# A change to a kernel

A Trainium2 kernel in Tile. Each change is traced through the code before it is run; then its result is given, and at the end why.

## The inputs

From the reference program:

~~~python
D_MODEL = 1024
BATCH = 1
SEQ = 256
DEPTH = 2
N_EVEN = (DEPTH + 1) // 2
N_ODD = DEPTH // 2
D_PLE = 256
EPS = 1e-6
CONV_GROUPS = 8
CONV_GROUP_DIM = 64
CONV_DIM = CONV_GROUPS * CONV_GROUP_DIM
CONV_WIDTH = 3
GMLP_HEADS = 8
GMLP_HEAD_DIM = 64
GMLP_DIM = GMLP_HEADS * GMLP_HEAD_DIM
GMLP_CHUNK = 128
EVEN_IN = 3 * CONV_DIM + 2 * GMLP_DIM
EVEN_MIX = CONV_DIM + GMLP_DIM
MLA_HEADS = 8
MLA_NOPE = 64
MLA_ROPE = 32
MLA_V = 64
MLA_QK = MLA_NOPE + MLA_ROPE
Q_LORA = 384
KV_LORA = 256
ROPE_THETA = 10000.0
ATTN_BLOCK = 128
MLSTM_HEADS = 4
MLSTM_QK = 64
MLSTM_V = 128
MLSTM_CHUNK = 64
ODD_IN = Q_LORA + KV_LORA + MLA_ROPE + 2 * MLSTM_HEADS * MLSTM_QK + 2 * MLSTM_HEADS * MLSTM_V + 2 * MLSTM_HEADS
ODD_MIX = MLA_HEADS * MLA_V + MLSTM_HEADS * MLSTM_V
D_FF = -(-8 * D_MODEL // (3 * 256)) * 256
DEPTH_2 = 1
N_MIXERS = 4
CONV_WIDTH_2 = 31
HGRN_EXPAND = 128
HGRN_HEADS = D_MODEL // HGRN_EXPAND
HGRN_CHUNK = 64
POOL_WINDOWS = (2, 4, 8, 16)
SB_HEADS = 16
def setup_inputs(seed=0):
    out = dict(first_inputs(seed))
    for name, value in second_inputs(seed + 1).items():
        if name != "x":
            out[name + "_2"] = value
    return out
def setup_inputs(seed=0):
    import zlib
    import numpy as np
    out = dict(_drawn_inputs(seed))
    spreads = {}
    factors = {'g_ple': 4.353,
     'ev_g_v': 3.758,
     'od_g_qa': 8.0,
     'od_g_kva': 8.0,
     'od_g_q': 8.0,
     'od_g_k': 8.0,
     'od_g_mh': 4.839,
     'ada_b_2': 5.266,
     'norm_mix_g_2': 8.0,
     'norm_ffn_g_2': 5.127,
     'conv_b_in_2': 8.0,
     'conv_b_dw_2': 8.0,
     'conv_ln_g_2': 8.0,
     'conv_ln_b_2': 8.0,
     'moe_b_rg_2': 8.0,
     'moe_b_re_2': 22.256}
    for name, (base, spread) in spreads.items():
        noise = np.random.default_rng([zlib.crc32(name.encode()), seed]).standard_normal(out[name].shape)
        drawn = base * np.exp(spread * noise) if base else spread * noise
        out[name] = __import__('jax').numpy.asarray(drawn.astype(out[name].dtype))
    for name, factor in factors.items():
        out[name] = (out[name] * factor).astype(out[name].dtype)
    return out
~~~

## The kernel

This version passes the check below. Parts that the changes do not touch are left out, as marked.

~~~python
import math
from contextlib import ExitStack
import concourse.bass as bass
import concourse.tile as tile
from concourse import mybir
from concourse._compat import with_exitstack
F32 = mybir.dt.float32
F32R = mybir.dt.float32r
BF16 = mybir.dt.bfloat16
I32 = mybir.dt.int32
AF = mybir.ActivationFunctionType
ALU = mybir.AluOpType
# ... lines 13 to 15 left out
D = 1024
# ... lines 17 to 19 left out
NEXP = 32
# ... lines 21 to 28 left out
def kernel_body(ctx, tc, A, out, stop=None):
    nc = tc.nc
    V, S, T, G, SP = nc.vector, nc.scalar, nc.tensor, nc.gpsimd, nc.sync
    ctx.enter_context(tc.manual_schedule())
    RING, SPLIT, EARLY, NEXT, WRING = SLOT_PLAN
    SLOTS = RING + SPLIT + EARLY + NEXT + WRING
    const = ctx.enter_context(tc.tile_pool(name="const", bufs=1))
    stats = ctx.enter_context(tc.tile_pool(name="stats", bufs=2))
    xp = ctx.enter_context(tc.tile_pool(name="xp", bufs=1))
    ring = ctx.enter_context(tc.tile_pool(name="ring", bufs=RING))
# ... lines 39 to 47 left out
    def act(o, i, f, scale=1.0, bias=0.0, accum_out=None):
        if accum_out is None:
            return S.activation(o, i, f, bias=bias, scale=scale)
        return S.activation(o, i, f, bias=bias, scale=scale, accum_out=accum_out)
    def tt(o, a, b, op, e=None):
        return (e or V).tensor_tensor(o, a, b, op=op)
    def ts(o, a, s1, s2, op0, op1=None, e=None):
        if op1 is None:
            return (e or V).tensor_scalar(o, a, s1, None, op0=op0)
        return (e or V).tensor_scalar(o, a, s1, s2, op0=op0, op1=op1)
    def stt(o, a, s, b, op0, op1, accum_out=None):
        if accum_out is None:
            return V.scalar_tensor_tensor(o, a, s, b, op0=op0, op1=op1)
        return V.scalar_tensor_tensor(o, a, s, b, op0=op0, op1=op1, accum_out=accum_out)
    def red(o, i, op):
        return V.tensor_reduce(o, i, op=op, axis=AX.X)
    MUL, ADD, SUB, MAX, MIN = ALU.mult, ALU.add, ALU.subtract, ALU.max, ALU.min
# ... lines 65 to 84 left out
        T.matmul(o, lhsT, rhs, start=start, stop=stop_)
# ... lines 86 to 94 left out
    def warm(n):
        if n:
            pt = psum("aux")
            for _ in range(n):
                T.matmul(pt, ones_b, ones_b[:, 0:1].to_broadcast([128, 512]), start=True, stop=True)
# ... lines 100 to 121 left out
    def prep(pieces=1, ahead=RING):
# ... lines 123 to 126 left out
        if k0 == 0:
            while len(raws) < min(i + ahead, len(seq)):
                load(pieces)
            if i in EARLY_AT:
                preload(1 + EARLY_AT.index(i))
# ... lines 132 to 140 left out
        act(hi[:, :f], src, AF.Copy)
# ... lines 142 to 157 left out
    X = xp.tile([128, 2, D], F32, name="X")
# ... lines 159 to 162 left out
    V.memset(ones_b, 1.0)
    ident = const.tile([128, 128], F32, name="ident")
    G.memset(ident, 1.0)
    G.affine_select(out=ident, in_=ident, pattern=[[1, 128]], compare_op=ALU.is_equal, fill=0.0,
                    base=0, channel_multiplier=-1)
    mhalf = const.tile([128, 8], F32, name="mhalf")
    G.memset(mhalf, -0.5)
# ... lines 170 to 172 left out
    G.memset(upper, 1.0)
    G.affine_select(out=upper, in_=upper, pattern=[[1, 128]], compare_op=ALU.is_ge, fill=0.0,
                    base=0, channel_multiplier=-1)
    supper_b = dconst.tile([128, 128], BF16, name="supper_b")
    G.memset(supper_b, 1.0)
    G.affine_select(out=supper_b, in_=supper_b, pattern=[[1, 128]], compare_op=ALU.is_gt, fill=0.0,
                    base=0, channel_multiplier=-1)
    ones = const.tile([128, 128], F32, name="ones")
    G.memset(ones, 1.0)
# ... lines 182 to 196 left out
    def t512(name, pool, bufs=2):
        return pool.tile([128, 512], F32, name=name, tag=name, bufs=bufs)
    x0T = {}
    for h in range(2):
        for g in range(2):
            x0T[h, g] = t512("cs" if h == 0 else "bs", l0).rearrange("p (k t) -> p k t", k=4)
# ... lines 203 to 205 left out
    def power(o, i, n):
        G.tensor_tensor(o, i, mhalf[:, :n], op=ALU.pow)
    def norm_stat(h, want_half=False, e=None):
        ss = stats.tile([128, 2], F32, name="ss", tag=f"ss{h}")
        pt = psum("aux")
        for c in range(2):
            act(pt, X[:, h, c * 512:(c + 1) * 512], AF.Square, scale=D ** -0.5,
                accum_out=ss[:, c:c + 1])
        ms = stats.tile([128, 1], F32, name="ms", tag=f"ms{h}")
        if e is None:
            stt(ms, ss[:, 0:1], EPS, ss[:, 1:2], ADD, ADD)
        else:
            tt(ms, ss[:, 0:1], ss[:, 1:2], ADD, e=e)
# ... lines 219 to 221 left out
        if want_half:
            tt(rs[:, 1:2], rs[:, 0:1], mhalf[:, 0:1], MUL, e=G)
        rstd[h] = rs
    def affine(dst, src, g, sc, bi=None):
        for i in range(4):
            k = 4 * g + i
            act(dst[:, i, :], src[:, i, :], AF.Identity, scale=sc[:, k:k + 1],
                bias=0.0 if bi is None else bi[:, k:k + 1])
    def x_split(h, g, gcol, src, bi=None):
        xf = small.tile([128, 4, 128], F32, name="xf", tag="xf")
        affine(xf, src, g, vc[:, gcol:gcol + 8] if isinstance(gcol, int) else gcol, bi)
        sl = slice(4 * g, 4 * g + 4)
        V.tensor_copy(xTh[:, h, sl, :], xf)
        tt(xTl[:, h, sl, :], xf, xTh[:, h, sl, :].bitcast(F32), SUB)
# ... lines 236 to 241 left out
    def diag_rstd(h):
        dg = small.tile([128, 128], F32, name="dg", tag=f"dg{h}", bufs=1)
        ts(dg, ident, rstd[h][:, 0:1], None, MUL, e=G)
# ... lines 245 to 256 left out
    def half_chunk(pt, n, h, blocks, x_of=xw, k0s=(0, 4), nks=(4, 4), first=True, last=True):
        for bi, w in enumerate(blocks):
            for kk in range(nks[bi]):
                hi, lo = w(kk)
                mm3(pt[:, :n], x_of(h, k0s[bi] + kk), (hi[:, :n], lo[:, :n]),
                    first and bi == 0 and kk == 0,
                    last and bi == len(blocks) - 1 and kk == nks[bi] - 1)
    def dense(n, evac, by_half=False):
# ... lines 265 to 274 left out
        for bi in range(2):
            b = nxt()
            for h in range(2):
                half_chunk(pts[h], n, h, [b], k0s=(4 * bi,), first=bi == 0, last=bi == 1)
                if bi == 1:
                    evac(h, pts[h][:, :n])
    def split_t(dst_hi, dst_lo, tp):
        act(dst_hi, tp, AF.Copy)
        tt(dst_lo, tp, dst_hi.bitcast(F32), SUB)
    def resid(h, n, pt):
        sl = X[:, h, n * 512:(n + 1) * 512]
        tt(sl, sl, pt, ADD)
    def x0_load(h, g):
        SP.dma_start(x0T[h, g], A["xT"][:, h, 4 * g:4 * g + 4, :])
    def x0_split(h, k):
        src, gk = x0T[h, k // 4][:, k % 4, :], vc[:, col["g_mix"] + k:col["g_mix"] + k + 1]
        act(xTh[:, h, k, :], src, AF.Copy, scale=gk)
        stt(xTl[:, h, k, :], src, gk, xTh[:, h, k, :].bitcast(F32), MUL, SUB)
    act(stats.tile([128, 1], F32, name="first", bufs=1), mhalf[:, 0:1], AF.Copy)
# ... lines 294 to 302 left out
    for k in range(4):
# ... lines 304 to 309 left out
        act(hi, src, AF.Copy)
# ... lines 311 to 330 left out
    def rope_tables():
        lp = mid
        posf = lp.tile([128, 2], F32, name="posf", bufs=1)
        V.tensor_copy(posf, pos_i)
        invf = lp.tile([128, 16], F32, name="invf", bufs=1)
        for j in range(16):
            V.memset(invf[:, j:j + 1], float(bass_f32(10000.0 ** (-2.0 * j / 32))))
# ... lines 338 to 340 left out
        for q, shift in enumerate((0.25, 0.0)):
# ... lines 342 to 353 left out
            for h in range(2):
                for w_, gn in enumerate((row("gq_pe"), row("gk_pe"))):
                    V_dst = rope[:, h, w_, q]
                    if q == 0:
                        tt(V_dst, gn.rearrange("p (a f) -> p a f", a=2),
                           kk[:, h:h + 1, :].to_broadcast([128, 2, 16]), MUL)
# ... lines 360 to 365 left out
    tt(wsT, wsT, upper[:, None, :].to_broadcast([128, 8, 128]), MUL, e=G)
    ada_pool, crow = [None], [None, False]
    def ada_load(q):
        while background and background[0][0] <= q - 3:
            background.pop(0)[1]()
        raw = ada_pool[0].tile([128, D], F32, name="ada", tag="ada", bufs=3)
# ... lines 372 to 377 left out
        ada_next.append((q, lambda: stt(raw, raw, 1.0, crow[0], MUL, MUL, accum_out=modc[:, q:q + 1])))
# ... lines 379 to 382 left out
    def ada_rows():
# ... lines 384 to 386 left out
        act(rows_, pt[0:48, 0:128], AF.Copy)
        G.dma_start(ada_row, rows_)
# ... lines 389 to 393 left out
    cs = [None, None]
# ... lines 395 to 397 left out
    V.memset(zcT[:, :, 0:2], 0.0)
    cv = mx.tile([128, 4, 256], F32, name="cv")
    def ev_v(h, pt):
        v_ = t512("gv", mx)
        act(v_, pt, AF.Gelu_apprx_tanh, scale=rstd[h][:, 0:1])
        sq = t512("sq", mx, 1)
        act(sq, v_, AF.Square)
        st = small.tile([128, 8], F32, name="st8", tag=f"st8{h}")
        red(st, sq.rearrange("p (a d) -> p a d", a=8), ADD)
# ... lines 407 to 411 left out
        fill(TG["v"][h], lambda: tt(v8, v8, r8[:, :, None].to_broadcast([128, 8, 64]), MUL))
    def ev_u(h, pt):
        u_ = t512("gu", mx)
        act(u_, pt, AF.Gelu_apprx_tanh, scale=rstd[h][:, 0:1])
        gu[h] = u_
    yb = [None, None]
    def spatial(h):
# ... lines 419 to 425 left out
        tt(m_.rearrange("p (a d) -> p a d", a=8), m_.rearrange("p (a d) -> p a d", a=8),
           vc[:, b0:b0 + 8][:, :, None].to_broadcast([128, 8, 64]), ADD)
# ... lines 428 to 430 left out
        t_ = psum("tp").rearrange("p (k t) -> p k t", k=4)
# ... lines 432 to 434 left out
    def ev_c(h, pt):
        cs[h] = t512("cs", mx)
        act(cs[h], pt, AF.Identity, scale=rstd[h][:, 0:1])
    def ev_x(h, pt):
        zc[h] = cs[h]
        stt(zc[h], pt, rstd[h][:, 0:1], cs[h], MUL, MUL)
        def tr():
# ... lines 442 to 444 left out
            act(zcT[:, :, 2 + 128 * h:130 + 128 * h], t_, AF.Copy)
# ... lines 446 to 453 left out
    def ev_b(h, pt):
        bs[h] = t512("bs", mx)
        act(bs[h], pt, AF.Identity, scale=rstd[h][:, 0:1])
        def tr():
# ... lines 458 to 462 left out
            act(yTh[:, h, 0:4, :], ya, AF.Copy)
# ... lines 464 to 476 left out
    def out_proj(korder, gcol, yw, want_half=False):
        pts = {}
        for n in range(2):
            b = nxt()
            for h in range(2):
                pts[n, h] = psum("mm")
                half_chunk(pts[n, h], 512, h, [b], x_of=yw, k0s=(korder[0],), nks=(4,), last=False)
        b2 = [nxt(True), nxt(True)]
        flush()
        for h in range(2):
            for n in range(2):
                half_chunk(pts[n, h], 512, h, [b2[n]], x_of=yw, k0s=(korder[1],), nks=(4,), first=False)
# ... lines 489 to 492 left out
    def ffn_ple(l, end, mid=None):
# ... lines 494 to 496 left out
        crow[:] = ap_.tile([128, D], F32, name="crow"), False
        G.dma_start(crow[0], row_bcast(A["c"], D))
# ... lines 499 to 502 left out
        at = {}
# ... lines 504 to 508 left out
        def ev_gate(h, pt):
            n = pt.shape[1]
            at[h] = t512("at", ap_, 3)
            act(at[h][:, :n], pt, AF.Silu, scale=rstd[h][:, 0:1])
# ... lines 513 to 535 left out
        for n in range(2):
            pts = [psum("mm"), psum("mm")]
            for bi in range(4):
                b = nxt()
                for h in range(2):
                    half_chunk(pts[h], 512, h, [b], x_of=aw, k0s=(DOWN_K[bi][0],), nks=(DOWN_K[bi][1],),
                               first=bi == 0, last=False)
            b2 = [nxt(True), nxt(True)]
            for h in range(2):
                half_chunk(pts[h], 512, h, b2, x_of=aw, k0s=(DOWN_K[4][0], DOWN_K[5][0]), nks=(4, 4),
                           first=False)
# ... lines 547 to 550 left out
        ppt = ap_.tile([128, 2, D], F32, name="pp", tag="aTl")
# ... lines 552 to 555 left out
        for n in range(2):
            for h in range(2):
# ... lines 558 to 561 left out
                act(pp[h][:, n * 512:(n + 1) * 512], pt, AF.Copy, scale=-0.5)
        hold.clear()
        flush()
        for n in range(2):
            def ev_ple(h, pt, n=n):
                tg = t512("at", ap_, 3)
                act(tg, pt, AF.Tanh, scale=rstd[h][:, 1:2])
                stt(tg, tg, -1.0, pp[h][:, n * 512:(n + 1) * 512], ADD, MUL)
                sl = X[:, h, n * 512:(n + 1) * 512]
                tt(sl, sl, tg, ADD)
                if n == 1:
                    end(h)
# ... lines 574 to 587 left out
    G.memset(cmask, 0.0)
    G.affine_select(out=cmask[:, 128:], in_=cmask[:, 128:], pattern=[[-1, 128]], compare_op=ALU.is_ge,
# ... lines 590 to 593 left out
    def mixer1():
# ... lines 595 to 598 left out
        G.dma_start(gmh, row_bcast(A["g_mh"], 512))
        def tile_of(tag, bufs):
            return lambda name, shape=(128, 512), dt=F32: mp.tile(list(shape), dt, name=name, tag=tag or name, bufs=bufs)
        own, lat, zt, sqt = tile_of(None, 1), tile_of("lat", 6), tile_of("zt", 4), tile_of("sq", 1)
# ... lines 603 to 615 left out
        def sumsq(o, i, n):
            act(sqt("sqj", (128, 512))[:, :n], i, AF.Square, accum_out=o)
        def lat_t(h, src, n, gcol, dh, dl):
# ... lines 619 to 622 left out
            for i in range(n):
                act(xf[:, i, :], t_[:, i, :], AF.Identity, scale=vc[:, gcol + i:gcol + i + 1])
            V.tensor_copy(dh, xf[:, :n, :])
            tt(dl, xf[:, :n, :], dh.bitcast(F32), SUB)
        def ev_a(h, pt):
            za[h] = zt(f"za{h}")
            act(za[h][:, :296], pt, AF.Identity, scale=rstd[h][:, 0:1])
# ... lines 630 to 636 left out
        def rope_apply(o, src, w_, h, nh):
            def b(q, i=None):
                t_ = rope[:, h, w_, q]
                if i is None:
                    return t_.rearrange("p a f -> p (a f)")[:, None, :].to_broadcast([128, nh, 32])
                return t_[:, i:i + 1, :].to_broadcast([128, nh, 16])
# ... lines 643 to 647 left out
        def ev_b(h, pt):
            ql[h] = zt(f"ql{h}")
            act(ql[h][:, :384], pt, AF.Identity, scale=rstd[h][:, 0:1])
# ... lines 651 to 664 left out
        def gates():
# ... lines 666 to 670 left out
            def log():
                act(af, af, AF.Exp, scale=-1.0)
# ... lines 673 to 678 left out
        def gates2(lf):
# ... lines 680 to 684 left out
            V.tensor_copy(F_, pt[:, 0:8].rearrange("p (h a) -> p h a", h=2))
# ... lines 686 to 688 left out
        def arow(h):
            t_ = psum("tp").rearrange("p (k t) -> p k t", k=4)
            for i in range(4):
                T.transpose(t_[:, i, :], mstat["a"][:, h, i:i + 1].to_broadcast([128, 128]), ident)
            cm = cmask[:, 128:256][:, None, :]
            if h == 0:
                W[0] = [own("w0a", (128, 2, 128)), own("w0b", (128, 2, 128))]
                W[1] = [own("w1a", (128, 2, 256)), own("w1b", (128, 2, 256))]
                for j in range(2):
                    tt(W[0][j], t_[:, 2 * j:2 * j + 2, :], cm.to_broadcast([128, 2, 128]), ADD)
                    V.tensor_copy(W[1][j][:, :, 0:128], t_[:, 2 * j:2 * j + 2, :])
            else:
                for j in range(2):
                    tt(W[1][j][:, :, 128:256], t_[:, 2 * j:2 * j + 2, :], cm.to_broadcast([128, 2, 128]), ADD)
# ... lines 703 to 709 left out
            act(em, em, AF.Exp, scale=-1.0)
# ... lines 711 to 714 left out
        def ev_c(h, pt):
            mqk[h] = zt(f"mqk{h}")
            act(mqk[h], pt, AF.Identity, scale=rstd[h][:, 0:1])
            def tr():
# ... lines 719 to 721 left out
                act(mT[:, :, h * 128:(h + 1) * 128], t_, AF.Copy)
            fill(TG["ct"][h], tr)
        def norm8(src, n, name):
            sq = sqt("sq8", (128, 8, n))
            act(sq, src, AF.Square)
            st = small.tile([128, 8], F32, name="st8", tag="st8" + name)
            red(st, sq, ADD)
# ... lines 729 to 731 left out
            return r8[:, :, None].to_broadcast([128, 8, n])
        def head_t(h, src, g, dst, scale=None):
# ... lines 734 to 736 left out
            if scale is None:
                act(dst, t_[0:96], AF.Copy)
            else:
                act(dst, t_[0:96], AF.Identity, scale=scale)
# ... lines 741 to 743 left out
        def k_scale(h):
            kk[h] = b3(f"kk{h}")
            tt(kk[h][:, :, 0:64], kn[h], heads["k", h], MUL)
            V.tensor_copy(kk[h][:, :, 64:96], kp[h].to_broadcast([128, 8, 32]))
# ... lines 748 to 760 left out
        def ev_v(h, pt):
            mv[h] = own(f"mv{h}")
            act(mv[h], pt, AF.Identity, scale=rstd[h][:, 0:1])
        def ev_o(h, pt):
            mo[h] = own(f"mo{h}")
            act(mo[h], pt, AF.Tanh, scale=rstd[h][:, 1:2])
# ... lines 767 to 770 left out
        def s1(g):
# ... lines 772 to 778 left out
            stt(P[g], pt, qk_scale, m_[:, None, :].to_broadcast([128, n, w_]), MUL, ADD)
# ... lines 780 to 782 left out
            for i in range(n):
                act(P[g][:, i, :], P[g][:, i, :], AF.Exp, bias=mx_[:, i:i + 1],
                    accum_out=rsum[h][:, hd + i:hd + i + 1])
        def s2(g):
# ... lines 787 to 791 left out
            act(PT[g], t_, AF.Copy)
# ... lines 793 to 801 left out
        def s4(h):
            V.reciprocal(rsum[h], rsum[h])
            y_ = lat("yc", (128, 8, 64))
            tt(y_, pvt[h].rearrange("p (a d) -> p a d", a=8), rsum[h][:, :, None].to_broadcast([128, 8, 64]), MUL)
# ... lines 806 to 824 left out
        def m2(g):
# ... lines 826 to 832 left out
            act(swT[g], t_[:, :n, :], AF.Copy)
# ... lines 834 to 843 left out
        def m4(h):
# ... lines 845 to 849 left out
            V.reciprocal(nd, nd)
            hm = zt("hm", (128, 4, 128))
            for a in range(2):
                tt(hm[:, 2 * a:2 * a + 2, :], pvt["m", h][:, 256 * a:256 * a + 256].rearrange("p (s d) -> p s d", s=2),
                   nd.rearrange("p (s a) -> p a s", s=2)[:, a, :][:, :, None].to_broadcast([128, 2, 128]), MUL)
            sq = sqt("sqm", (128, 4, 128))
            act(sq, hm, AF.Square)
            st = small.tile([128, 4], F32, name="stm", tag="stm")
            red(st, sq, ADD)
# ... lines 859 to 863 left out
        def m4b(h):
            hm, r4 = mstat["y", h], mstat["r", h]
            ts(r4, r4, -0.5, None, MUL)
            tt(hm, hm, r4[:, :, None].to_broadcast([128, 4, 128]), MUL)
# ... lines 868 to 881 left out
        for h in range(2):
            kn[h], vv[h] = zt(f"kn{h}", (128, 8, 64)), own(f"vv{h}", (128, 8, 64))
            for n in range(2):
# ... lines 885 to 889 left out
                act(kn[h][:, 4 * n:4 * n + 4, :], pv[:, :, 0:64], AF.Identity, scale=rq[h][:, 0:1])
                act(vv[h][:, 4 * n:4 * n + 4, :], pv[:, :, 64:128], AF.Identity, scale=rq[h][:, 0:1])
# ... lines 892 to 895 left out
        for h in range(2):
            qs[h] = b3(f"qs{h}")
            for n in range(2):
# ... lines 899 to 901 left out
                act(qs[h][:, 4 * n:4 * n + 4, :], pt[:, :384].rearrange("p (a d) -> p a d", a=4),
                    AF.Identity, scale=rq[h][:, 2:3])
# ... lines 904 to 962 left out
    def preload(n):
        while len(moe_w) < min(n, 6 * NEXP):
            q = len(moe_w)
            pair, r = divmod(q, 12)
            s_ = q % SLOTS
            if s_ < EARLY:
                t_ = early.tile([128, 2048], F32, name="ew", tag="ew")
            elif s_ < EARLY + NEXT:
                t_ = nexts.tile([128, 2048], F32, name="nw", tag="nw")
            elif s_ < EARLY + NEXT + RING:
                t_ = ring.tile([128, 2048], F32, name="raw", tag="raw")
            elif s_ < EARLY + NEXT + RING + WRING:
                t_ = wring.tile([128, 2048], F32, name="wr", tag="wr")
            else:
                t_ = split.tile([128, 2048], F32, name="hl", tag="hl")
            if q < 6 * NEXP - 2:
                SP.dma_start(t_, A["moe"][2 * pair + r % 2, r // 2])
            moe_w.append(t_)
            if q == 6 * NEXP - 1:
                for c in range(2):
                    for e in range(2):
                        o, i = (w_.rearrange("p (k c n) -> p k c n", k=2, c=2)[:, :, c, :]
                                for w_ in (moe_w[q - 1 + e], A["moe"][2 * pair + e, 5]))
                        SP.dma_start(o, i)
# ... lines 987 to 989 left out
    nexts = ctx.enter_context(tc.tile_pool(name="nexts", bufs=NEXT, reuse_waits="tile"))
    preload(EARLY + NEXT)
# ... lines 992 to 1006 left out
    G.dma_start(wcv, A["w_conv"])
    wsh = wcv.rearrange("p (m n) -> p m n", m=8)
    wtap = cu.tile([128, ONDVE, 31], F32, name="wtap")
    G.dma_start(wtap, A["w_tap"])
    UW = 288
    taps, u4, reads = {}, {}, []
    def conv_taps_w(m):
        taps[m] = cu.tile([128, 32, 32], F32, name="taps", tag="taps", bufs=3)
        tt(taps[m], wsh[:, m, :, None].to_broadcast([128, 32, 32]),
           eye[:, None, :].to_broadcast([128, 32, 32]), MUL, e=G)
    def conv_u(m, pt):
        sg = cu.tile([128, 256], F32, name="sg", tag="sg", bufs=2)
        act(sg, pt[:, 256:512], AF.Tanh, scale=0.5, bias=hbias[:, 8 + m:9 + m])
        a_ = cu.tile([128, 256], F32, name="a_", tag="a_", bufs=2)
        act(a_, pt[:, 0:256], AF.Identity, scale=0.5, bias=hbias[:, m:m + 1])
        if m < ONDVE:
            u = cu.tile([128, UW], F32, name=f"u{m}")
        else:
            u = cu.tile([128, UW], F32, name="u", tag="u", bufs=2)
            G.memset(u[:, 286:UW], 0.0)
        G.memset(u[:, 0:30], 0.0)
# ... lines 1028 to 1034 left out
        G.dma_start(ud, u)
# ... lines 1036 to 1044 left out
    G.memset(per_d, 1.0 / D)
    sums = {"pool": None, "dve": None}
    kept, squared = [], []
    def conv_sums(m):
        sq = squares[:, len(squared) % 2, :]
        squared.append(m)
        act(sq, yc[:, m, :], AF.Square)
        new = (yc[:, m, :], sq)
# ... lines 1053 to 1063 left out
        elif sums["pool"] is None:
            sums["pool"] = squares[:, 2:4, :]
            for i in range(2):
                G.tensor_copy(sums["pool"][:, i, :], new[i])
        else:
            for i in range(2):
                tt(sums["pool"][:, i, :], sums["pool"][:, i, :], new[i], ADD, e=G)
# ... lines 1071 to 1115 left out
    for h in range(2):
# ... lines 1117 to 1120 left out
        for m in range(3):
# ... lines 1122 to 1126 left out
            act(um[m, h], o, AF.Copy)
# ... lines 1128 to 1149 left out
    def r_start():
        iota_i = small.tile([128, 512], I32, name="iota_i", tag="xf")[:, 0:64]
        G.iota(iota_i, pattern=[[1, 64]], base=0, channel_multiplier=0)
        V.tensor_copy(iota64, iota_i)
        ts(iom, iota64[:, 0:32], -64.0, None, ADD)
        ts(iota64, iota64, -FAR, None, ADD)
        wr = vc[:, col["w_r"]:col["w_r"] + 288].rearrange("p (k n) -> p k n", k=8)
        gs = small.tile([128, 512], F32, name="gs", tag="xf")[:, 0:288].rearrange("p (k n) -> p k n", k=8)
        tt(gs, wr, modc[:, 24:32, None].to_broadcast([128, 8, 36]), MUL)
        shw = rtile("shw", 36, pool=cp)
        red(shw, gs.rearrange("p k n -> p n k"), ADD)
        gw = wr
        tt(gw, wr, moe_g[:, :, None].to_broadcast([128, 8, 36]), MUL)
# ... lines 1163 to 1170 left out
    def r_transpose(h, g):
        t_ = psum("tp").rearrange("p (k t) -> p k t", k=4)
# ... lines 1173 to 1176 left out
        if g == 0 or h == 1:
            act(dst, t_, AF.Copy)
        else:
            V.tensor_copy(dst, t_)
# ... lines 1181 to 1185 left out
    def first(l, n, v, i=None):
# ... lines 1187 to 1191 left out
    def r_choose(h):
# ... lines 1193 to 1195 left out
        ig = first(lg[:, h, 0:4], 4, vg)
# ... lines 1197 to 1199 left out
        tt(em.rearrange("p (g e) -> p g e", g=4), lg[:, h, 4:36].rearrange("p (g e) -> p g e", g=4),
           out_[:, :, None].to_broadcast([128, 4, 8]), ADD)
        i1 = first(em, 32, v1)
# ... lines 1203 to 1205 left out
        first(em, 32, v2, i2)
        stt(asg[:, h, :], iom, i2, o1, EQ, ADD)
        def gates():
# ... lines 1209 to 1213 left out
            act(eg, lg[:, h, 0:4], AF.Exp, bias=nv[:, 0:1], accum_out=sg_)
            act(p2_, v2, AF.Exp, bias=nv[:, 1:2])
            stt(p1_, p2_, 1.0, sg_, ADD, MUL)
            V.reciprocal(p1_, p1_)
# ... lines 1218 to 1221 left out
    def r_rank():
# ... lines 1223 to 1229 left out
        act(cnt, rp[:, 64:96], AF.Copy)
# ... lines 1231 to 1233 left out
    for step in TG["plan"].split():
# ... lines 1235 to 1240 left out
        elif step == "o":
            preload(len(moe_w) + 1)
# ... lines 1243 to 1248 left out
        elif step == "R":
# ... lines 1250 to 1259 left out
    wring = ctx.enter_context(tc.tile_pool(name="wring", bufs=WRING, reuse_waits="tile"))
    preload(EARLY + NEXT + RING + WRING)
# ... lines 1262 to 1266 left out
    for i in range(2):
        for h in range(2):
            T.matmul(cs_[i][:, h:h + 1], sums["dve"][:, i, h * 128:(h + 1) * 128], per_d, start=True, stop=True)
        if i == 0:
            V.tensor_copy(mo_[:, 0:2], cs_[0][:, 0:2])
            tt(mo_[:, 2:4], mo_[:, 0:2], mo_[:, 0:2], MUL)
    warm(W_[2])
    for i in range(2):
        T.transpose(mb[:, i * 128:(i + 1) * 128], mo_[:, i:i + 1].to_broadcast([128, 128]), ident)
# ... lines 1276 to 1278 left out
    for i in range(2):
        T.transpose(rb[:, i * 128:(i + 1) * 128], lv[:, 2 + i:3 + i].to_broadcast([128, 128]), ident)
    g1row = cp.tile([128, D], F32, name="g1row", tag="row")
    G.dma_start(g1row, row_bcast(ada_row[16:24, :], D))
# ... lines 1283 to 1287 left out
    def ln_act(m):
        act(yc[:, m, :], yc[:, m, :], AF.Silu, scale=vc[:, cg + m:cg + m + 1], bias=vc[:, cb + m:cb + m + 1])
        act(xTh[:, :, m, :], yc[:, m, :].rearrange("p (h t) -> p h t", h=2), AF.Copy)
# ... lines 1291 to 1305 left out
    def xn_hi(h):
        for c in range(2):
            sl = slice(512 * c, 512 * c + 512)
            act(xn[0][:, h, sl], X[:, h, sl], AF.Copy, scale=rstd[h][:, 0:1])
    def xn_lo(h, c):
        sl = slice(512 * c, 512 * c + 512)
        stt(xn[1][:, h, sl], X[:, h, sl], rstd[h][:, 0:1], xn[0][:, h, sl].bitcast(F32), MUL, SUB)
# ... lines 1313 to 1342 left out
    norm_stat(1, e=G)
# ... lines 1344 to 1354 left out
    moe = ctx.enter_context(tc.tile_pool(name="moe", bufs=1, side="right", reuse_waits="tile"))
    psm = ctx.enter_context(tc.tile_pool(name="psm", bufs=1, space=PSUM))
    def pbank(tag):
        return psm.tile([128, 512], F32, name=tag, tag=tag, bufs={"acc": 4, "gu": 2, "w": 2}[tag])
    preload(SLOTS)
    yhl = moe.tile([128, 2, D], F32R, name="yhl")
    yh, yl = yhl[:, 0, :], yhl[:, 1, :]
    xg = moe.tile([128, 8, 256], F32, name="xg")
    def gather_out(k, src, n):
        o = xg[:, k, :n]
        if k % 2:
            ts(o, src, moe_g[:, k:k + 1], modc[:, 24 + k:25 + k], MUL, ADD)
        else:
            act(o, src, AF.Identity, scale=moe_g[:, k:k + 1], bias=modc[:, 24 + k:25 + k])
    def gather(oh, n):
        for g in range(2):
            tp = pbank("w").rearrange("p (k t) -> p k t", k=4)
            for i in range(4):
                k = 4 * g + i
                for h in range(2):
                    T.matmul(tp[:, i, :n], X[:, h, k * 128:(k + 1) * 128], oh[:, h, :n], start=h == 0, stop=h == 1)
            for i in range(4):
                gather_out(4 * g + i, tp[:, i, :n], n)
    def gather2(oh, gs):
        for g in gs:
            tp = pbank("w").rearrange("p (k t) -> p k t", k=2)
            for i in range(2):
                k = 2 * g + i
                for h in range(2):
                    for j in range(2):
                        T.matmul(tp[:, i, :], xn[j][:, h, k * 128:(k + 1) * 128], oh[:, h, :],
                                 start=j + h == 0, stop=j + h == 2)
            for i in range(2):
                gather_out(2 * g + i, tp[:, i, :], 256)
    def way_back(oh_g, n, into=None):
        tp = pbank("w")
        for h in range(2):
            T.transpose(tp[:n, h * 128:(h + 1) * 128], oh_g[:, h, :n], ident)
        if into is None:
            og_ = moe.tile([128, 2, 128], F32R, name="ogT", tag="ogT", bufs=1)
            gc = moe.tile([128, 1], F32, name="gc", tag="gc", bufs=2)
            red(gc, tp[:, 0:256], ADD)
            ts(og_.rearrange("p h t -> p (h t)"), tp[:, 0:256], 0.0, None, ALU.not_equal)
            return og_, gc
        V.tensor_copy(into[:n], tp[:n, 0:256].rearrange("p (h t) -> p h t", h=2))
        return into
    def expert(weights, n_e, between=None, after0=None, s0=0):
        n = 64 * n_e
        pg, pu = pbank("gu"), pbank("gu")
        for b in range(4):
            ws = weights(b)
            o = pg if b < 2 else pu
            for kk in range(4):
                for e in range(n_e):
                    k = 4 * (b % 2) + kk
                    T.matmul(o[64 * e:64 * e + 64, :], xg[:, k, s0 + 64 * e:s0 + 64 * e + 64],
                             ws[e][:, kk * 512:(kk + 1) * 512], start=k == 0, stop=k == 7)
            if b == 0 and after0 is not None:
                after0()
            if b == 1:
                hid = moe.tile([128, 512], F32, name="hid", tag="hid", bufs=1)
                act(hid[:n], pg[:n], AF.Silu)
                if between is not None:
                    between()
        tt(hid[:n], pu[:n], hid[:n], MUL)
        return hid
    def down(hid, weights, n_e, y, before=lambda j: None, gates_of=None, final=False):
        n = 64 * n_e
        before(0)
        tp = pbank("w").rearrange("p (k t) -> p k t", k=4)
        for i in range(4):
            T.transpose(tp[:, i, :n], hid[:n, i * 128:(i + 1) * 128], ident[:n, :n])
        hT = hid.rearrange("p (k t) -> p k t", k=4)
        act(hT[:, :, :n], tp[:, :, :n], AF.Copy)
        before(1)
        py = [pbank("w"), pbank("w")]
        def part(b, kk, c, e):
            k = 2 * (b - 4) + kk
            T.matmul(py[c][64 * e:64 * e + 64, :], hT[:, k, 64 * e:64 * e + 64],
                     ws[e][:, kk * 1024 + c * 512:kk * 1024 + (c + 1) * 512], start=k == 0, stop=k == 3)
# ... lines 1435 to 1441 stand in the diff
                stt(y[:, sl], py[c], gc, end[0][:, sl], MUL, MUL)
            else:
                act(yh[:, sl], py[c], AF.Copy, scale=gc)
                stt(yl[:, sl], py[c], gc, yh[:, sl].bitcast(F32), MUL, SUB)
        for b in range(4, 6):
            ws = weights(b)
            before(b)
            if final and b == 5:
                for kk in range(2):
                    for e in range(2):
                        part(b, kk, 0, e)
# ... lines 1453 to 1458 stand in the diff
                return
            for kk in range(2):
                for c in range(2):
                    for e in range(n_e):
                        part(b, kk, c, e)
        for c in range(2):
            out(c)
    acc = {(h, c): pbank("acc") for h in range(2) for c in range(2)}
# ... lines 1467 to 1474 stand in the diff
    NP = NEXP // 2
    onehots, backs = {}, {}
    def pair_slots(i):
        t_ = moe.tile([128, 2, 128], F32, name="oh", tag="oh_g", bufs=1)
        for h in range(2):
            for e in range(2):
                q = 2 * i + e
                ts(t_[:, h, 64 * e:64 * e + 64], iota64, rank[:, h, q:q + 1], gate[:, h, q:q + 1], EQ, MUL)
        onehots[i] = t_
    def two_pairs(i):
        t_ = moe.tile([128, 2, 256], F32R, name="oh2", tag="oh2", bufs=1)
        for h in range(2):
# ... lines 1487 to 1492 stand in the diff
        R = ring.tile([128, 2048], F32, name="raw", tag="raw").rearrange("p (h d) -> p h d", h=2)
        G.dma_start(rows_[0:1, 0:D], row_bcast(ada_row[40:48, :], D, 1))
        G.dma_start(rows_[0:1, D:2 * D], A["final_g"])
        end.extend([rows_[:, 0:D], rows_[:, D:2 * D], R, ring.tile([128, 2048], F32, name="raw", tag="raw")])
    def spread(j, on_dve=()):
        for c in range(2):
            sl = slice(512 * c, 512 * c + 512)
            pt = pbank("w")
            T.matmul(pt, ones[0:1, :], end[j][0:1, sl], start=True, stop=True)
            if c in on_dve:
                V.tensor_copy(end[j][:, sl], pt)
            else:
                act(end[j][:, sl], pt, AF.Copy)
    def gather_up(h):
        for c in range(2):
            sl = slice(512 * c, 512 * c + 512)
            tt(end[2][:, h, sl], acc[h, c], end[0][:, sl], MUL)
            tt(end[2][:, h, sl], end[2][:, h, sl], X[:, h, sl], ADD)
    prev = None
    ones2 = [two_pairs(0)]
    xn_lo(1, 0)
    gather2(ones2[0], (0, 1))
    xn_lo(1, 1)
    more = moe.tile([128, 32], F32, name="more", tag="more")
    upto = rtile("upto", 32, pool=moe)
    before = rtile("before", 32, pool=moe)
    nblk = moe.tile([1, 1], I32, name="nblk")
    def start():
        gather2(ones2[0], (2, 3))
        for f in late:
            f()
        pair_slots(0)
        ts(more, cnt, 64.0, None, ALU.is_gt)
        for lim in (128.0, 192.0):
            stt(more, cnt, lim, more, ALU.is_gt, ADD)
        V.tensor_tensor_scan(upto, ones[:, 0:32], more, 0.0, op0=MUL, op1=ADD)
        tt(before, upto, more, SUB)
        V.tensor_copy(nblk, upto[0:1, 31:32])
# ... lines 1531 to 1537 stand in the diff
            ts(oe, upto, bt, None, ALU.is_gt)
            stt(oe, before, bt, oe, ALU.is_le, MUL)
            tmp = moe.tile([128, 32], F32, name="more", tag="more")
            sel = moe.tile([128, 8], F32, name="sel")
            def pick(j, src):
                tt(tmp, src, oe, MUL)
                red(sel[:, j:j + 1], tmp, ADD)
            for h in range(2):
                pick(h, rank[:, h, :])
                pick(2 + h, gate[:, h, :])
            pick(4, before)
            pick(5, iota64[:, 0:32])
            tt(sel[:, 6:7], bt, sel[:, 4:5], SUB)
            ts(sel[:, 6:7], sel[:, 6:7], 1.0, 64.0, ADD, MUL)
            ts(sel[0:1, 5:6], sel[0:1, 5:6], FAR, None, ADD)
            eid = moe.tile([1, 1], I32, name="eid")
            V.tensor_copy(eid, sel[0:1, 5:6])
            e_reg = nc.values_load(eid[0:1, 0:1], engines=(mybir.EngineType.SP,), min_val=0, max_val=NEXP - 1)
            oh_r = spare[:, D + 288:D + 544].rearrange("p (h t) -> p h t", h=2)
            oh_g = moe.tile([128, 2, 128], F32, name="oh", tag="oh_g", bufs=1)
            for h in range(2):
                tt(sel[:, h:h + 1], sel[:, h:h + 1], sel[:, 6:7], SUB)
                for t_, sc in ((oh_r, rstd[h][:, 0:1]), (oh_g, sel[:, 2 + h:3 + h])):
                    ts(t_[:, h, 0:64], iota64, sel[:, h:h + 1], sc, EQ, MUL)
# ... lines 1562 to 1568 stand in the diff
            down(hid, weights, 1, spare[:, 0:D])
            for h in range(2):
                combine(h, og_, spare[:, 0:D], False, False, 64)
            ts(bt, bt, 1.0, None, ADD)
    def spread_ends():
        spread(0)
        spread(1, on_dve=(0, 1))
    for i in range(NP):
# ... lines 1577 to 1583 stand in the diff
                combine2(j, prev[0], i == 1, final)
                if final:
                    gather_up(j)
            if i % 2 and not final and j == 0:
                gather2(ones2[0], (0, 1, 2, 3))
            if j == 1:
# ... lines 1590 to 1597 stand in the diff
            ones2[0] = two_pairs(i + 1)
        hid = expert(weights, 2, spread_ends if final else None, None if i else start, 128 * (i % 2))
        down(hid, weights, 2, end[3] if final else None, back, gates_of=lambda i=i: backs[i][1], final=final)
        prev = backs[i]
# ... lines 1602 to 1618 stand in the diff
        power(last[h], ss[h][:, 0:1], 1)
    for c in range(2):
        sl = slice(512 * c, 512 * c + 512)
        tt(fin[:, sl], R[:, 1, sl], frow[:, sl], MUL)
    for c in range(2):
        sl = slice(512 * c, 512 * c + 512)
        stt(R[:, 0, sl], R[:, 0, sl], last[0], frow[:, sl], MUL, MUL)
        SP.dma_start(out[0, 0:128, sl], R[:, 0, sl])
        act(fin[:, sl], fin[:, sl], AF.Copy, scale=last[1])
        S.dma_start(out[0, 128:256, sl], fin[:, sl])
def bass_f32(x, bits=24):
    m, e = math.frexp(x)
    return math.ldexp(round(m * (1 << bits)), e - bits)
# ... lines 1632 to 1638 stand in the diff
TG = {
    "v": (6, 6),
    "sp": (17, 36),
    "yt": (12, 12),
    "xt": (17, 8),
    "bt": (13, 9),
    "bd": (8, 3, 2),
    "at": (37, 0),
    "pt": 21,
    "la": (10, 21),
    "lq": (0, 0),
    "ga": (15, 2, 4, 8, 4, 10),
    "ct": (8, 10),
    "c0": (18, 12, 6, 4, 0, 8),
    "c1": (2, 10, 4, 3, 8, 4, 4, 0, 1, 4, 4, 0),
    "c2": (7, 3, 0, 13, 0, 2, 0, 0, 2, 3, 3, 9, 3, 0, 7, 3),
    "c3": (1, 4, 1, 17, 4, 10, 0, 1, 1, 4, 4, 3, 7, 9, 0),
    "cx": (23, 0),
    "tu": 10,
    "rt": (13, 21, 16),
    "no": 1,
    "bg": (12, 10),
    "w": (0, 0, 0, 3, 10, 0, 19, 4, 5, 2),
    "plan": "R i3 i4 r i5 i6 t r c2 i7 c3 s c4 r p p p c5 c7 c6",
}
PIVOT = (2, 3)
K8 = ((0, 4), (4, 4))
DOWN_K = ((0, 4), (4, 4), (8, 4), (12, 2), (14, 4), (18, 4))
FULL = DFF // 512
def weight_plan():
    plan = []
    def cols(name, l, ks, spans):
        for c0, n in spans:
            for k0, nk in ks:
                plan.append((nk, [(name, l, k0, c0, n)]))
    def ffn_ple(l):
        for j in range(FULL):
            cols("w_gate", l, K8, [(512 * j, 512)])
            cols("w_up", l, K8, [(512 * j, 512)])
        for k0, nk in K8:
            plan.append((nk, [("w_gate", l, k0, 512 * FULL, 256), ("w_up", l, k0, 512 * FULL, 256)]))
        cols("w_down", l, DOWN_K, [(0, 512), (512, 512)])
        cols("w_ple_proj", l, [(0, 2)], [(0, 1024)])
        cols("w_ple_gate", l, K8, [(0, 512), (512, 512)])
    cols("ev_w_in", 0, K8, [(2048, 512), (1536, 512), (512, 512), (1024, 512), (0, 512)])
    for ks in ([(4, 4)], [(0, 4)]):
        cols("ev_w_out", 0, ks, [(0, 512), (512, 512)])
    ffn_ple(0)
    for k0, nk in K8:
        plan.append((nk, [("od_w_in", 0, k0, 384, 288), ("od_w_in", 0, k0, 2208, 8)]))
    cols("od_w_in", 0, K8, [(0, 384), (672, 512)])
    cols("od_w_kv_up", 0, [(0, 2)], [(0, 1024)])
    cols("od_w_q_up", 0, [(0, 3)], [(0, 384), (384, 384)])
    cols("od_w_in", 0, K8, [(1184, 512), (1696, 512)])
    for ks in ([(4, 4)], [(0, 4)]):
        cols("od_w_out", 0, ks, [(0, 512), (512, 512)])
    ffn_ple(1)
    for m in range(8):
        plan.append((8, [("conv_w_in_2", 0, 0, 128 * m, 128), ("conv_w_in_2", 0, 0, 1024 + 128 * m, 128)]))
    cols("conv_w_out_2", 0, K8, [(0, 512), (512, 512)])
    return plan
COLS = (("g_mix", 16), ("g_ffn", 16), ("g_ple", 16), ("ev_w_conv", 12), ("ev_b_s", 8),
        ("norm_mix_g_2", 8), ("conv_b_in_2", 16), ("conv_b_dw_2", 8), ("conv_ln_g_2", 8),
        ("conv_ln_b_2", 8), ("od_g_qa", 3), ("od_g_kva", 2), ("g_q", 1), ("g_k", 1),
        ("norm_ffn_g_2", 8), ("ada_b", 48), ("w_r", 288))
ROWS = (("gq_pe", 32), ("gk_pe", 32), ("b_gate", 8), ("b_r", 36))
def offsets(plan, value):
    out, o = {}, 0
    for name, n in plan:
        out[name] = value(o, n)
        o += n
    return out, o
def col_plan():
    return offsets(COLS, lambda o, n: o)
def row_plan():
    return offsets(ROWS, lambda o, n: (o, n))
def lay_out(I):
    import numpy as np
    f4 = np.float32
    plan = weight_plan()
# ... lines 1719 to 1730 left out
    w32 = np.concatenate([np.asarray(I["conv_w_dw_2"])[0], np.zeros((1, D), f4)])
# ... lines 1732 to 1738 left out
    return {
# ... lines 1740 to 1749 left out
        "ada": np.asarray(I["ada_w_2"])[0].T.reshape(48, 128, D),
        "g_v": np.asarray(I["ev_g_v"]).reshape(1, 512),
        "g_mh": np.asarray(I["od_g_mh"]).reshape(1, 512),
        "moe": np.stack([
# ... lines 1754 to 1757 left out
        "final_g": np.asarray(I["final_g_2"]).reshape(1, D),
        "c": np.asarray(I["c_2"]).reshape(1, D),
# ... lines 1760 to 1776 left out
~~~

## The check

Each version is built for the chip and then run in the instruction-level simulator with its race detector on. The run must end, and the outputs must be finite and agree with the reference within bounds. A version can fail by a data race, a semaphore race, a deadlock, NaN or inf, wrong values, a read of memory that it has not written, or a refusal by the build. The simulator fills memory that was never written with NaN and refuses most reads of bytes that still belong to an earlier tile. Tile gives a tile its slot at its first write; tiles of one tag take their slots in the order in which the code first writes them, while other ready work may be reordered; a deadlock over slots is found when the kernel is built.

## Change 1, to the kernel above

~~~diff
--- before.py
+++ after.py
@@ -1435,7 +1435,7 @@
         def out(c):
             sl = slice(512 * c, 512 * c + 512)
             if gates_of is None:
-                (act(y[:n, sl], py[c][:n], AF.Copy) if c else V.tensor_copy(y[:n, sl], py[c][:n]))
+                tt(y[:n, sl], py[c][:n], end[0][:n, sl], MUL)
                 return
             gc = gates_of()
             if final:
@@ -1453,6 +1453,8 @@
                 out(0)
                 act(yh[:, 0:512], y[:, 0:512], AF.Copy)
                 tt(yl[:, 0:512], y[:, 0:512], yh[:, 0:512].bitcast(F32), SUB)
+                for h in range(2):
+                    T.matmul(acc[h, 1], zo[:, 0:1].to_broadcast([1, 128]), zo[:, 1:2].to_broadcast([1, 512]), start=True, stop=False)
                 for kk, e in ((0, 0), (1, 0), (0, 1), (1, 1)):
                     part(b, kk, 1, e)
                 out(1)
@@ -1467,8 +1469,8 @@
     def combine(h, og_, y, first, last, n=128, cs=(0, 1)):
         for c in cs:
             T.matmul(acc[h, c], og_[:n, h, :], y[:n, c * 512:(c + 1) * 512], start=first, stop=last)
-    def combine2(h, og_, first, last, cs=(0, 1)):
-        for c in cs:
+    def combine2(h, og_, first, last):
+        for c in range(2):
             sl = slice(512 * c, 512 * c + 512)
             T.matmul(acc[h, c], og_[:, h, :], yh[:, sl], start=first, stop=False)
             T.matmul(acc[h, c], og_[:, h, :], yl[:, sl], start=False, stop=last)
@@ -1487,6 +1489,9 @@
             tt(t_[:, h, :].rearrange("p (q s) -> p q s", q=4), iota64[:, None, :].to_broadcast([128, 4, 64]),
                rank[:, h, 2 * i:2 * i + 4, None].to_broadcast([128, 4, 64]), EQ)
         return t_
+    zo = moe.tile([1, 2], BF16, name="zo")
+    G.memset(zo[:, 0:1], 0.0)
+    G.memset(zo[:, 1:2], 1.0)
     end = []
     def start_ends():
         rows_ = ring.tile([128, 2048], F32, name="raw", tag="raw")
@@ -1531,7 +1536,7 @@
     def more_blocks():
         bt = rtile("bt", 1, pool=moe)
         V.memset(bt, 0.0)
-        spare = end[3]
+        spare = nexts.tile([128, 2048], F32, name="nw", tag="nw")
         n_more = nc.values_load(nblk[0:1, 0:1], min_val=0, max_val=7)
         with tc.For_i(0, n_more, 1):
             oe = spare[:, D + 256:D + 288]
@@ -1562,7 +1567,7 @@
             gather(oh_r, 64)
             og_ = way_back(oh_g, 64, into=spare[:, D:D + 256].rearrange("p (h t) -> p h t", h=2))
             def weights(b):
-                t_ = nexts.tile([128, 2048], F32, name="nw", tag="nw")
+                t_ = wring.tile([128, 2048], F32, name="wr", tag="wr")
                 SP.dma_start(t_, A["moe"][bass.ds(e_reg, 1), b].rearrange("a p n -> p (a n)"))
                 return [t_]
             hid = expert(weights, 1)
@@ -1577,7 +1582,7 @@
         final = i == NP - 1
         def weights(b, i=i, final=final):
             q = 12 * i + 2 * b
-            preload(q + SLOTS if final else min(q + SLOTS, 12 * (NP - 1) + AT_LOOP))
+            preload(q + SLOTS)
             return moe_w[q:q + 2]
         def back(j, i=i, prev=prev, final=final):
             if prev is not None and j < 2:
@@ -1590,8 +1595,6 @@
                 backs[i] = way_back(onehots[i], 128)
             if i == NP - 2 and j == 5:
                 start_ends()
-        if final:
-            more_blocks()
         if i:
             pair_slots(i)
         if i % 2 and not final:
@@ -1602,17 +1605,21 @@
     last, R, frow = {}, end[2], end[1]
     og_, y = prev[0], end[3]
     og32 = og_.bitcast(F32)
-    fin = nexts.tile([128, 2048], F32, name="nw", tag="nw")[:, 0:D]
     ss = [stats.tile([128, 2], F32, name="fs", tag=f"fs{h}", bufs=1) for h in range(2)]
     for h in range(2):
-        combine2(h, og_, True, True, cs=(0,))
+        T.matmul(acc[h, 0], og_[:, h, :], yh[:, 0:512], start=True, stop=False)
+    more_blocks()
+    sq = moe.tile([128, 512], F32, name="hid", tag="hid", bufs=1)
+    fin = nexts.tile([128, 2048], F32, name="nw", tag="nw")[:, 0:D]
     for h in range(2):
-        combine(h, og32, y, True, True, cs=(1,))
+        T.matmul(acc[h, 0], og_[:, h, :], yl[:, 0:512], start=False, stop=True)
+    for h in range(2):
+        combine(h, og32, y, False, True, cs=(1,))
     for c in range(2):
         sl = slice(512 * c, 512 * c + 512)
         for h in range(2):
             tt(R[:, h, sl], R[:, h, sl], acc[h, c], ADD)
-            act(hid, R[:, h, sl], AF.Square, scale=D ** -0.5, accum_out=ss[h][:, c:c + 1])
+            act(sq, R[:, h, sl], AF.Square, scale=D ** -0.5, accum_out=ss[h][:, c:c + 1])
     for h in range(2):
         ts(ss[h][:, 0:1], ss[h][:, 0:1], EPS, ss[h][:, 1:2], ADD, ADD, e=G)
         last[h] = stats.tile([128, 1], F32, name="fr", tag=f"fr{h}", bufs=1)
@@ -1632,7 +1639,6 @@
 SLOT_PLAN = 3, 8, 3, 2, 5
 SCRATCH = 2048
 EARLY_AT = (74, 77, 80)
-AT_LOOP = 8
 ONDVE = 2
 LN_AHEAD = 2
 LATE = (6, 7)
~~~

### Trace

1. The hunks, in the diff's order.
- `out(c)` without gates: the PSUM copy becomes `tt(y[:n, sl], py[c][:n], end[0][:n, sl], MUL)`, a new read of `end[0]`.
- Final `down`: two new matmuls write `acc[h, 1]` from the new tile `zo` with `start=True, stop=False`.
- `combine2` loses its `cs` argument.
- New bf16 tile `zo` [1, 2] in `moe`, set by two GpSimd memsets.
- `spare` moves from `end[3]` (tag "raw") to a new tile of tag "nw" (pool `nexts`).
- The loop's weight tiles move from tag "nw" to tag "wr" (pool `wring`).
- `preload(q + SLOTS)` loses the cap by `AT_LOOP`.
- `more_blocks()` is removed from the start of the final pair.
- Tail: groups open on `acc[h, 0]`, then `more_blocks()` runs. New tile `sq` (tag "hid") follows, `fin` is allocated after the loop, and the groups close.
- The constant `AT_LOOP` is removed.

2. `zo` and the zeroing matmuls. Both elements are written by memset before the final `down` is traced. The operands are bf16 in SBUF on partition 0: lhsT [1, 128], rhs [1, 512]. The output is [128, 512] fp32, one bank. The product is 0·1 = 0, and the first-matmul flag sets the written bits on all four quadrants. Is the old sum in `acc[h, 1]` lost? `before(0)` and `before(1)` run `combine2(j, prev[0], i == 1, final)` and `gather_up(j)` earlier in the same `down`, and `gather_up` reads `acc[h, c]` into `end[2]`. The zeroing comes later in trace order on the same tile, so Tile orders it after that read. `warm` already streams a rhs broadcast along the free dimension. The broadcast bf16 lhsT is new, and no printed line forbids it. The Trainium skill does not say whether a zero-step stationary operand is refused.

3. Accumulation flags in the tail. `acc[h, 0]` gets `start=True` with `yh`, then any loop trips (`combine(..., False, False, 64)`), then `yl` with `stop=True`. `acc[h, 1]` gets the zero matmul, the loop trips, then `combine(h, og32, y, False, True, cs=(1,))`. The four `acc` tiles are separate banks ("acc": 4). The Trainium skill, "PSUM — Partial Sum Buffer", states that the first-matmul flag clears bits only in the bank of its output. No group therefore clears another's bits. With zero trips the sums equal the old ones.

4. Gate scaling of the extra blocks. Before the change, the loop's contribution entered `acc` ahead of `gather_up`, which multiplies by `end[0]`. Now it enters after, and `tt(R, R, acc, ADD)` applies no factor. The new `out` supplies it: `py[c][:n] * end[0][:n, sl]`. The factor depends on the column only, so applying it before `combine` gives the same value. `spread(0)` writes all 128 partitions of `end[0]` during the final `expert`, which now precedes the loop. One input is in PSUM and one in SBUF, both from partition 0, which is legal on VectorE.

5. Tiles live across the loop include `og_` ("ogT"), `yhl`, `end[0..3]`, `X`, `acc`. Does the body take their slots? `way_back` runs with `into=` set, so it allocates no "ogT" tile. `out` with `gates_of is None` returns before touching `yh` or `yl`. `end[3]` is no longer overwritten, because `spare` is its own tile. The body overwrites `xg`, which nothing after the loop reads. These survive.

6. Tag "hid", `bufs=1`. The final pair's `hid` is last read by `part(b, kk, 1, e)` before the loop. The loop's `hid` takes the slot next, then `sq` after the loop. The old Square wrote the final pair's `hid`, which would have held the slot across the loop; the switch to `sq` removes that use. The "oh_g" tile `onehots[15]` is consumed by `way_back` during the final `down`, before the loop's `oh_g` is written. The "gu" and "w" banks are released the same way.

7. Reads inside `spare`. `oe` at columns 1280:1312 is written by `ts` before `stt` reads it. `oh_r` at 1312:1568 viewed [128, 2, 128] is written on `[:, h, 0:64]` and read as `oh[:, h, :64]`. `into[:64]` covers 1024:1280 and is read as `og_[:64, h, :]`. `y[:64, 0:1024]` is written by `out` for both c before `combine` reads it. `way_back(oh_g, 64)` transposes `oh_g[:, h, :64]`, which is written. Every read has its write earlier in the same trip.

8. Slot map, with `SLOT_PLAN = 3, 8, 3, 2, 5`: RING 3, SPLIT 8, EARLY 3, NEXT 2, WRING 5, SLOTS 21. `s_` 0-2 is early, 3-4 nexts, 5-7 ring, 8-12 wring, 13-20 split. There are 192 tiles. 189 = 9·21, so tiles 189-191 are early, and 168-188 have `s_` = 0-20. The last "nw" tiles are 171 and 172, the last "raw" tiles 173-175, and the last "wr" tiles 176-180.

9. Preload without the cap. The old cap was 12·15 + 8 = 188, so it held back only tiles 188-191. At i = 14 the calls are b = 0..5, q = 168..178, giving targets 189, 191, then 192.
- b = 0: tile 188 (split, ninth-oldest slot) reuses the slot of tile 167, read by pair 13 at b = 5, already traced.
- b = 1, q = 170: tiles 189 and 190 reuse the slots of 168 and 169, read at b = 0, already traced.
- b = 2, q = 172: tile 191 reuses the slot of 170, read at b = 1. The column-split DMAs into 190 and 191 go out here.

A middle trip, i = 7, b = 3, has q = 90 and loads up to tile 110, which reuses the slot of 89, read at b = 2. Each slot's previous readers precede the load in trace order, so no cycle forms.

10. "nw", "wr" and "raw" around the loop. Tiles 171 and 172 are done in pair 14, so both "nw" slots are free. `spare` takes one at its first write in the loop, and `fin` takes the other after it. Tile 180 ("wr") is read at i = 15, b = 0, so all five "wr" slots are free before the loop. The body allocates six "wr" tiles on five slots. The sixth needs the first released, and the first's readers are the b = 0 matmuls, earlier in the body. The "raw" tiles `rows_`, `R` and `end[3]` fill three slots after 173-175 end at pair 14, b = 3, before `start_ends` at j = 5.

11. Zero trips. `spare` is allocated outside the loop and accessed only inside it, so it may never be written at run time; nothing outside reads it. How Tile releases such a tile is not in the printed lines. PSUM use stays 4 + 2 + 2 banks, and `zo` adds one padded slot, so no space sum is formed.

12. Weighing. No traced step leads to a fault. The riskiest new access is `combine(h, og32, y, False, True, cs=(1,))`, which accumulates without a start flag. It is closed by the zero matmul into `acc[h, 1]` with `start=True`. What remains open is builder behaviour for the broadcast `zo` operands and for groups spanning the loop, which no printed line shows failing. The forecast is a pass.

Verdict before the run: it passes the check (chance of passing: 70 in 100).

### Result

The version passed the check. It also gave the right result on a Trainium2 chip.

## Why change 1 passed

A near version deadlocked:

~~~text
DeadlockException: Deadlock detected!
Tile hid_8993 (needed by I-8899, BassTileLoopBlock from kernel.py::1541) is waiting for a slot of tag 'hid' (without tag= or offset=, a tile's tag is its name) of pool 'moe' (bufs=1); all of that tag's slots are held by hid_8793.
If the tiles on a line above must be live at the same time, raise bufs= for their tag or give some of them another tag.
  line 1778, in kernel: with tile.TileContext(nc) as tc:
~~~

From that version to this one:

~~~diff
--- before.py
+++ after.py
@@ -1606,9 +1606,10 @@
     og_, y = prev[0], end[3]
     og32 = og_.bitcast(F32)
-    fin = nexts.tile([128, 2048], F32, name="nw", tag="nw")[:, 0:D]
     ss = [stats.tile([128, 2], F32, name="fs", tag=f"fs{h}", bufs=1) for h in range(2)]
     for h in range(2):
         T.matmul(acc[h, 0], og_[:, h, :], yh[:, 0:512], start=True, stop=False)
     more_blocks()
+    sq = moe.tile([128, 512], F32, name="hid", tag="hid", bufs=1)
+    fin = nexts.tile([128, 2048], F32, name="nw", tag="nw")[:, 0:D]
     for h in range(2):
         T.matmul(acc[h, 0], og_[:, h, :], yl[:, 0:512], start=False, stop=True)
@@ -1619,5 +1620,5 @@
         for h in range(2):
             tt(R[:, h, sl], R[:, h, sl], acc[h, c], ADD)
-            act(hid, R[:, h, sl], AF.Square, scale=D ** -0.5, accum_out=ss[h][:, c:c + 1])
+            act(sq, R[:, h, sl], AF.Square, scale=D ** -0.5, accum_out=ss[h][:, c:c + 1])
     for h in range(2):
         ts(ss[h][:, 0:1], ss[h][:, 0:1], EPS, ss[h][:, 1:2], ADD, ADD, e=G)
~~~

The weakest place is the tag "hid", which has one slot (`bufs=1`). The change moves `more_blocks()` from the start of the final pair to the tail, between the final `down` and the closing Square activations. The loop body calls `expert(weights, 1)`, which allocates a new "hid" tile. In the kernel before the change, the loop ran before the final pair's `hid` was first written, so the slot was free and `act(hid, R[:, h, sl], AF.Square, ...)` could reuse that tile at the end.

The near version moved the loop but kept that line. The final pair's `hid` then had an access after the loop and could not be released before it. The message names the wait: `hid_8993`, needed by the loop block I-8899, waits for a slot of tag 'hid', and `hid_8793` holds the only one. `hid_8793` is likely the final pair's tile.

The rule comes from the message: tiles of one tag that must be live together need that many slots. The passing version allocates `sq` with tag "hid" after `more_blocks()` and squares into it. The final pair's `hid` now ends at `part(b, kk, 1, e)`, so the slot passes from that tile to the loop's tile and then to `sq`. The message does not name "nw"; moving `fin` alone was not run.

The trace in hindsight. Step 6 decided it. Step 2 is not false: it left open whether the broadcast bf16 lhsT is accepted, and the build and the chip run settle that it is. Step 9 is false in "ninth-oldest slot": tile 188 has `s_` = 20, the eighth and last of the split slots 13-20; its predecessor 167 is right. Step 11's doubt about releasing `spare` is settled for the build. The reuse distance of 21 in step 9 rested on left-out lines (the `split` and `early` pools, earlier tiles of those tags). The runs do not show the loop's trip count, so the in-loop values of steps 3, 4 and 7 may not have been exercised.

To carry over. When a loop or call is moved to a later point, list each tag it allocates and check whether an earlier tile of that tag is still read or written after the new position. With `bufs=1`, even a scratch write to the old tile holds the slot and deadlocks the build if it cannot be issued before the loop, as here, where `tc.manual_schedule()` keeps each engine in written order.
